# Two-layer modulated network: delta rule, differential attention, recurrence, windowed attention, FFN

A Trainium2 kernel in Tile, and a series of changes to it. Each change is traced through the code, then its result is given.

The kernel carries 768 tokens, 256 context and 512 latent, feature-major as eight [128, 768] tiles through two layers. Layer 0 combines a chunked gated delta rule with differential attention, layer 1 a linear recurrence with sliding-window attention, and an FFN follows in each layer. `wload` brings each weight block in by DMA and splits it into `hi` and `lo` parts, and `mm3` runs three matmuls per block into PSUM; VectorE, ScalarE and GpSimd do the elementwise work, and of these GpSimd does not touch PSUM. Many working tiles share the tag "s" of a slot pool, 22 slots in `sp`, while PSUM is divided among tags such as "big", "gs" and "pj". The framework derives the waits from each tile's readers and writers, and a new tile whose tag has no free slot waits until an earlier tile of that tag is released.

## The inputs

The reference program's inputs, by name, type and shape:

~~~text
x: float32 [1, 512, 1024]
c: float32 [1, 1024]
ctx: float32 [1, 256, 1024]
c_ctx: float32 [1024]
w_ada: float32 [2, 1024, 6144]
b_ada: float32 [2, 6144]
norm_mix: float32 [2, 1024]
norm_ffn: float32 [2, 1024]
ffn_w_up: float32 [2, 1024, 5632]
ffn_conv: float32 [2, 3, 5632]
ffn_w_down: float32 [2, 2816, 1024]
final_norm: float32 [1024]
ev_w_in: float32 [1, 1024, 3600]
ev_w_out: float32 [1, 1024, 1024]
diff_lambda: float32 [1, 4, 64]
diff_subln: float32 [1, 128]
gdn_conv: float32 [1, 4, 1536]
gdn_a_log: float32 [1, 2, 4]
gdn_dt_bias: float32 [1, 2, 4]
gdn_norm: float32 [1, 128]
od_w_in: float32 [1, 1024, 1792]
od_w_out: float32 [1, 1024, 1024]
lru_conv: float32 [1, 4, 512]
lru_conv_b: float32 [1, 512]
lru_wa: float32 [1, 2, 8, 64, 64]
lru_ba: float32 [1, 2, 512]
lru_wx: float32 [1, 2, 8, 64, 64]
lru_bx: float32 [1, 2, 512]
lru_lambda: float32 [1, 2, 512]
swa_sink: float32 [1, 8]
~~~

## The kernel

This version passes the check below. Parts that the changes do not touch are left out, as marked.

~~~python
import math
from contextlib import ExitStack, contextmanager
import numpy as np
import concourse.bass as bass
import concourse.tile as tile
from concourse import mybir
F32 = mybir.dt.float32
F32R = mybir.dt.float32r
BF16 = mybir.dt.bfloat16
AF = mybir.ActivationFunctionType
ALU = mybir.AluOpType
AX = mybir.AxisListType
PSUM = bass.MemoryType.PSUM
DRAM = bass.MemoryType.DRAM
P = 128
D = 1024
KT = D // P
NC = 256
NL = 512
T = NC + NL
NCH = T // P
FFN = 2816
NH = FFN // P
EPS = 1e-6
NEG = -1e30
BIG = 1024
C0 = NC
L0C = 2 * NC
_SM = {}
_NSM = 0
def _reg(name, n):
    global _NSM
    _SM[name] = (_NSM, n)
    _NSM += n
# ... lines 35 to 40 left out
_CN = {}
_NCN = 0
def _regc(name, n):
    global _NCN
    _CN[name] = (_NCN, n)
    _NCN += n
# ... lines 47 to 49 left out
def _consts():
    c = np.zeros((P, _NCN), np.float32)
    def put(n, v):
        o, w = _CN[n]
        c[:, o:o + w] = v
# ... lines 55 to 68 left out
    col = np.tile(np.arange(64, dtype=np.float32), NL // 64)
# ... lines 70 to 89 left out
HALVES = ((0, T // 2), (T // 2, T))
# ... lines 91 to 95 left out
def _fm(v):
    v = np.asarray(v).reshape(-1, P)
    return v.T
# ... lines 99 to 104 left out
    def put(n, v):
        o, w = _SM[n]
        sm[:, o:o + w] = v
# ... lines 108 to 162 left out
    def __init__(self, t):
        self.t = t
    def __getitem__(self, i):
        return self.t[i[0], i[1].start - NC:i[1].stop - NC]
class Norm:
    def __init__(self, k, xs, alloc, small=0):
        self.small = small
        self.k, self.nc, self.xs, self.alloc = k, k.nc, xs, alloc
        self.acc = alloc([P, T], F32, "acc")
        self.r = k.slot([P, T], F32, "rstd", k.sp)
# ... lines 173 to 181 left out
    def finish(self, ps, seg=(0, T), sq=None):
        sq = sq or self.sq
        if self.small:
            nc, k, (a, b) = self.nc, self.k, seg
            n = (b - a) // P
            st = k.small(n, "st")
            for i in range(n):
                t = slice(a + i * P, a + i * P + P)
                nc.tensor.matmul(ps[:, i:i + 1], self.acc[:, t], k.c("ones")[:, 0:1], start=True, stop=False)
                nc.tensor.matmul(ps[:, i:i + 1], sq[:, t], k.c("ones")[:, 0:1], start=False, stop=True)
            nc.scalar.activation(st, ps[:, 0:n], AF.Sqrt, bias=k.c("eps"), scale=1.0 / D)
            nc.vector.reciprocal(st, st)
            for i in range(n):
                o = 256 + a + i * P
                nc.tensor.matmul(ps[:, o:o + P], st[:, i:i + 1].to_broadcast([P, P]), k.c("ident"), start=True, stop=True)
            nc.scalar.activation(self.r[:, a:b], ps[:, 256 + a:256 + b], AF.Copy)
        else:
            nc, (a, b) = self.nc, seg
            for i, j in ((NC, T), (0, NC)):
                i, j = max(i, a), min(j, b)
                if i < j:
                    nc.tensor.matmul(ps[:, 256 + i:256 + j], self.k.c("ones"), self.acc[:, i:j], start=True, stop=False)
                    nc.tensor.matmul(ps[:, 256 + i:256 + j], self.k.c("ones"), sq[:, i:j], start=False, stop=True)
            self.k.rstd_from(ps[:, 256 + a:256 + b], b - a, 1.0 / D, self.r[:, a:b])
        return self.r
class K:
    def __init__(self, ctx, tc, ap, out, dbg=None):
# ... lines 209 to 217 left out
        self.cp = ctx.enter_context(tc.tile_pool(name="cp", bufs=1))
        self.wr = ctx.enter_context(tc.tile_pool(name="wr", bufs=WRAW))
        self.sp = ctx.enter_context(tc.tile_pool(name="sp", bufs=SLOTS))
        self.whl = ctx.enter_context(tc.tile_pool(name="whl", bufs=WHL))
        self.cur = self.sp
        self.smt = self.cp.tile([P, _NSM], F32, name="smt")
        self.cst = self.cp.tile([P, _NCN], F32, name="cst")
        nc.sync.dma_start(self.smt, ap["sm"])
        nc.scalar.dma_start(self.cst, ap["cst"])
    def nm(self, s):
        self.n += 1
        return f"{s}_{self.n}"
    def sm(self, name, i=None, n=1):
        o, w = _SM[name]
        return self.smt[:, o:o + w] if i is None else self.smt[:, o + i:o + i + n]
    def c(self, name):
        o, w = _CN[name]
        return self.cst[:, o:o + w]
    def slot(self, shape, dt=F32, nm="s", pool=None, **kw):
        return (pool or self.cur).tile(shape, dt, tag="s", name=self.nm(nm), **kw)
    @contextmanager
    def slots(self, nm, n):
        with self.tc.tile_pool(name=nm, bufs=n, reuse_waits="tile") as p:
# ... lines 241 to 243 left out
    def small(self, n, nm="t"):
        return self.cp.tile([P, n], F32, name=self.nm(nm))
    def big(self, nm="big", tag="big"):
        return self.pp.tile([P, BIG], F32, tag=tag, bufs=self.pcfg[tag], name=self.nm(nm))
    def sml(self, nm="sml", tag="sml"):
        return self.pp.tile([P, 512], F32, tag=tag, bufs=self.pcfg[tag], name=self.nm(nm))
    def acc(self, nm, tag="big", halves=False):
        o = P if halves else 256
        return self.big(nm, tag)[:, o:o + T]
    def gs(self, nm="gs"):
        return self.sml(nm, "gs")
    @contextmanager
    def psum(self, nm, **cfg):
        with self.tc.tile_pool(name=nm, bufs=1, space=PSUM, reuse_waits="tile") as pp:
# ... lines 258 to 262 left out
    def third(self):
        with self.tc.tile_pool(name=self.nm("whx"), bufs=2, reuse_waits="tile") as self.whx:
            yield
        self.whx = None
    def dump(self, name, t):
        if name in self.dbg:
            self.nc.sync.dma_start(self.dbg[name], t)
    def wload(self, src, nk, w=P):
        nc = self.nc
        raw = self.wr.tile([P, nk, w], F32, tag="raw", bufs=WRAW, name=self.nm("raw"))
        nc.sync.dma_start(raw, src)
        step = 4 * P // w if w >= P else nk
        his, los = [], []
        for a in range(0, nk, step):
            b = min(a + step, nk)
            self.nw += 1
            pool, n = (self.whx, 2) if self.whx and self.nw % 6 >= 4 else (self.whl, WHL)
            hi = pool.tile([P, b - a, w], F32R, tag="hi", bufs=n, name=self.nm("hi"))
            lo = pool.tile([P, b - a, w], F32R, tag="lo", bufs=n, name=self.nm("lo"))
            nc.scalar.activation(hi, raw[:, a:b], AF.Copy)
            eng = nc.gpsimd if self.lopool and self.nw % self.lopool == 0 else nc.vector
            eng.tensor_tensor(lo, raw[:, a:b], hi.bitcast(F32), op=ALU.subtract)
            his += [hi[:, i, :] for i in range(b - a)]
            los += [lo[:, i, :] for i in range(b - a)]
        return his, los
    def mm3(self, W, xs, segs):
        nc = self.nc
        hi, lo = W
        last = len(xs) - 1
        for n, (xh, xl) in enumerate(xs):
            for ps, a, b in segs:
                nc.tensor.matmul(ps, hi[n], xh[:, a:b], start=n == 0, stop=False)
                nc.tensor.matmul(ps, hi[n], xl[:, a:b], start=False, stop=False)
            for ps, a, b in segs:
                nc.tensor.matmul(ps, lo[n], xh[:, a:b], start=False, stop=n == last)
    def mm3_joint(self, Ws, pss, xs, segs):
        nc = self.nc
        last = len(xs) - 1
        for a, b in segs:
            for n, (xh, xl) in enumerate(xs):
                for (hi, lo), ps in zip(Ws, pss):
# ... lines 304 to 306 left out
                    nc.tensor.matmul(o, hi[n], xl[:, a:b], start=False, stop=n == last)
    def proj_joint(self, srcs, u, segs, nm="pj", tag="big"):
        Ws = [self.wload(src, KT) for src in srcs]
        pss = [self.acc(nm, tag) for _ in srcs]
        self.mm3_joint(Ws, pss, u, segs)
        return pss
    def segs(self, ps, lat=True, cx=True):
        if lat and cx:
            return [(ps[:, a:b], a, b) for a, b in HALVES]
        return [(ps[:, a:b], a, b) for a, b in (((NC, T),) if lat else ()) + (((0, NC),) if cx else ())]
    def split(self, y, w=T, pool=None, hpool=None, hp=0, **kw):
# ... lines 318 to 323 left out
        else:
            nc.scalar.activation(h[:, a:T], y, AF.Copy)
        nc.vector.tensor_tensor(l[:, a:T], y, h[:, a:T].bitcast(F32), op=ALU.subtract)
        return h, l
    def rstd_from(self, ps_ap, w, scale, out, lnbias=None):
        nc = self.nc
        nc.scalar.activation(out, ps_ap, AF.Ln, bias=self.c("eps"), scale=scale)
        if lnbias is None:
            nc.scalar.activation(out, out, AF.Exp, scale=-0.5)
        else:
            nc.scalar.activation(out, out, AF.Exp, scale=-0.5, bias=lnbias)
        return out
    def modulate(self, xs, A, B, r, segs=SEGS0, us=None, vp=None, mp=()):
        nc = self.nc
        for a, b in segs:
            st = 0 if a >= NC else 1
            for kt in range(KT):
                h, l = us[kt][0][:, a:b], us[kt][1][:, a:b]
                if vp is None:
                    v = self.slot([P, b - a], F32, "v")
                else:
                    v = vp.tile([P, NL], F32, tag="v", name=self.nm("v"), bufs=NV)[:, 0:b - a]
                Ak, Bk = A[st][:, kt:kt + 1], B[st][:, kt:kt + 1]
                if kt in mp:
                    nc.gpsimd.tensor_tensor(v, xs[kt][:, a:b], r[:, a:b], op=ALU.mult)
                    nc.scalar.activation(v, v, AF.Identity, bias=Bk, scale=Ak)
                    nc.scalar.activation(h, v, AF.Copy)
                    nc.gpsimd.tensor_tensor(l, v, h.bitcast(F32), op=ALU.subtract)
                    continue
                nc.vector.scalar_tensor_tensor(v, xs[kt][:, a:b], Ak, r[:, a:b], op0=ALU.mult, op1=ALU.mult)
                nc.scalar.activation(h, v, AF.Identity, bias=Bk)
                nc.vector.scalar_tensor_tensor(l, v, Bk, h.bitcast(F32), op0=ALU.add, op1=ALU.subtract)
        return us
    def useg(self, pool):
        return [(self.slot([P, T], F32R, "uh", pool), self.slot([P, T], F32R, "ul", pool)) for _ in range(KT)]
    def conv(self, ps, taps, pl, y, lat_only=False, bias=None, main=None):
        nc = self.nc
        k = len(taps)
# ... lines 362 to 376 left out
    def log1p_exp_neg_abs(self, x, n, nm):
        nc = self.nc
        t = self.slot([P, 4, n], F32, nm)
        e, z, z2, q = (t[:, i, :] for i in range(4))
        nc.vector.tensor_scalar(e, x, -1.0, None, op0=ALU.mult)
        nc.vector.tensor_tensor(e, e, x, op=ALU.min)
        nc.scalar.activation(e, e, AF.Exp)
        nc.vector.tensor_scalar(q, e, 2.0, None, op0=ALU.add)
        nc.vector.reciprocal(q, q)
        nc.vector.tensor_tensor(z, e, q, op=ALU.mult)
        nc.vector.tensor_tensor(z2, z, z, op=ALU.mult)
        nc.vector.tensor_scalar(q, z2, 2.0 / 15.0, 2.0 / 13.0, op0=ALU.mult, op1=ALU.add)
        for cf in (2.0 / 11.0, 2.0 / 9.0, 2.0 / 7.0, 2.0 / 5.0, 2.0 / 3.0, 2.0):
            nc.vector.tensor_tensor(q, q, z2, op=ALU.mult)
            nc.vector.tensor_scalar(q, q, cf, None, op0=ALU.add)
        nc.vector.tensor_tensor(q, q, z, op=ALU.mult)
        return q
    def softplus(self, x, n, nm):
        nc = self.nc
        q = self.log1p_exp_neg_abs(x, n, nm)
        nc.vector.scalar_tensor_tensor(q, x, 0.0, q, op0=ALU.max, op1=ALU.add)
        return q
    def ada_init(self):
        nc = self.nc
        self.sv = self.small(16, "sv")
        nc.scalar.activation(self.sv, self.sm("c"), AF.Tanh, scale=0.5)
        nc.vector.scalar_tensor_tensor(self.sv, self.sv, 1.0, self.sm("c"), op0=ALU.add, op1=ALU.mult)
        nc.vector.tensor_scalar(self.sv, self.sv, 0.5, None, op0=ALU.mult)
        nl = self.small(8, "nl")
        nc.vector.tensor_scalar(nl, self.sm("llam"), -1.0, None, op0=ALU.mult)
        sp = self.softplus(nl, 8, "spl")
        self.Aneg = self.small(8, "Aneg")
        nc.vector.tensor_scalar(self.Aneg, sp, -4.0, None, op0=ALU.mult)
        self.Apos = self.small(8, "Apos")
        nc.vector.tensor_scalar(self.Apos, sp, 4.0, None, op0=ALU.mult)
        self.hb = self.small(16, "hb")
        o0 = _SM["lba"][0]
        nc.vector.tensor_scalar(self.hb, self.smt[:, o0:o0 + 16], 0.5, None, op0=ALU.mult)
        self.mod = [[self.small(48, f"mod{l}{s}") for s in range(2)] for l in range(2)]
    def ada0(self, j, tag="sml"):
        nc = self.nc
        ps = self.sml("adaps", tag)
        for half in range(4):
            raw = self.adp.tile([P, 2, 512], F32, tag="raw", bufs=NAD, name=self.nm("adaw"))
            nc.sync.dma_start(raw, self.ap["ada0"][j][:, half * 2:half * 2 + 2, :])
            for k in range(2):
                kt = half * 2 + k
                nc.tensor.matmul(ps[0:2, :], self.sv[:, 2 * kt:2 * kt + 2], raw[:, k, :], start=kt == 0, stop=kt == KT - 1)
        rows = self.cp.tile([2, 512], F32, tag="rows", name=self.nm("rows"), bufs=1)
        nc.scalar.activation(rows, ps[0:2, :], AF.Copy)
        p2 = ps
        for f in range(4):
            nc.tensor.matmul(p2[:, 2 * f:2 * f + 2], rows[:, f * P:(f + 1) * P], self.c("ident")[0:2, 0:2], start=True, stop=True)
        v = p2[:, 0:8].rearrange("p (f s) -> p s f", s=2)
        for s in range(2):
            nc.vector.tensor_tensor(self.mod[0][s][:, 4 * j:4 * j + 4], v[:, s, :], self.sm("b_ada0", 4 * j, 4), op=ALU.add)
    def srow_init(self, pool, silu=True):
        nc = self.nc
        t = pool.tile([P, 3, D], F32, tag="srow", name=self.nm("srow"), bufs=1)
        self.srow, self.junk = t[:, 0:2, :], t[:, 2, :]
        nc.sync.dma_start(self.srow.rearrange("p s d -> p (s d)"), self.ap["crow"].to_broadcast([P, 2 * D]))
        if silu:
            nc.scalar.activation(self.srow, self.srow, AF.Silu)
        else:
            for s in range(2):
                nc.scalar.activation(self.junk, self.srow[:, s, :], AF.Tanh, scale=0.5)
                nc.vector.tensor_scalar(self.srow[:, s, :], self.srow[:, s, :], 0.5, None, op0=ALU.mult)
                nc.vector.scalar_tensor_tensor(self.srow[:, s, :], self.junk, 1.0, self.srow[:, s, :], op0=ALU.add, op1=ALU.mult)
    def ada_vec(self, src, l, j, streams, pool, raw=None):
        nc = self.nc
        raw = raw or self.wr.tile([P, D], F32, tag="raw", bufs=WRAW, name=self.nm("ada1w"))
# ... lines 448 to 453 left out
        elif streams == 2:
            nc.vector.scalar_tensor_tensor(junk, raw, 1.0, self.srow[:, 0, :], op0=ALU.mult, op1=ALU.mult, accum_out=col(0))
        if streams == 2 or not pool:
            i = streams - 1
            nc.vector.scalar_tensor_tensor(raw, raw, 1.0, self.srow[:, i, :], op0=ALU.mult, op1=ALU.mult, accum_out=col(i))
    def ada0_next(self, n):
        for _ in range(n):
            j = self.a0next
            self.ada_vec(self.ap["ada0t"][j - 16], 0, j, 2, True)
            self.a0next += 1
    def ada_bias(self, l, j0, j1, streams=2):
        for s in range(streams):
            m = self.mod[l][s][:, j0:j1]
            self.nc.vector.tensor_tensor(m, m, self.sm(f"b_ada{l}", j0, j1 - j0), op=ALU.add)
    def AB(self, l, m, g, streams=2):
        nc = self.nc
        A, B = [], []
        for s in range(streams):
            a = self.small(8, "A")
            nc.vector.scalar_tensor_tensor(a, self.mod[l][s][:, 8 * (m + 1):8 * (m + 2)], 1.0, self.sm(g), op0=ALU.add, op1=ALU.mult)
            A.append(a)
            B.append(self.mod[l][s][:, 8 * m:8 * (m + 1)])
        return A, B
    def loadx(self, pool=None, eng=None):
        xs = []
        for kt in range(KT):
            x = self.slot([P, T], F32, "x", pool)
            (eng or self.nc.sync).dma_start(x, self.ap["xT"][:, kt, :])
            xs.append(x)
        return xs
    def resid(self, xs, m, ps, segs, l, mi):
        nc = self.nc
        for a, b in segs:
            nc.vector.scalar_tensor_tensor(xs[m][:, a:b], ps[:, a:b],
                                           self.mod[l][0 if a >= NC else 1][:, 8 * mi + m:8 * mi + m + 1],
                                           xs[m][:, a:b], op0=ALU.mult, op1=ALU.add)
# ... lines 490 to 505 left out
    def lam_prep(self):
        nc = self.nc
        s1 = self.small(1, "s1")
        s2 = self.small(1, "s2")
        jk = self.slot([P, 64], F32, "jk")
        lv = self.sm("lamv")
        nc.vector.scalar_tensor_tensor(jk, lv[:, 0:64], 1.0, lv[:, 64:128], op0=ALU.mult, op1=ALU.mult, accum_out=s1)
        nc.vector.scalar_tensor_tensor(jk, lv[:, 128:192], 1.0, lv[:, 192:256], op0=ALU.mult, op1=ALU.mult, accum_out=s2)
        nc.scalar.activation(s1, s1, AF.Exp)
        nc.scalar.activation(s2, s2, AF.Exp)
        self.nlam = self.small(1, "nlam")
        nc.vector.tensor_tensor(self.nlam, s2, s1, op=ALU.subtract)
        lam_init = 0.8 - 0.6 * math.exp(0.0)
        nc.vector.tensor_scalar(self.nlam, self.nlam, -lam_init, None, op0=ALU.add)
        self.sg = self.small(1, "sg")
        nc.vector.tensor_scalar(self.sg, self.sm("subln"), 1.0 - lam_init, None, op0=ALU.mult)
    def attn_head(self, h, qk, Vh, o, pool, ae):
        nc = self.nc
        ident = self.c("ident")
        for (t0, nt, k1) in ((2, 2, T), (4, 2, T), (0, 2, NC)):
            nkt = k1 // P
            wts = [pool.tile([P, 3, 256], F32, tag="wT", name=self.nm("wT"), bufs=NWT) for _ in range((nkt + 2) // 3)]
            for qi in range(nt):
                qt = t0 + qi
                es = []
                st = pool.tile([P, 6], F32, tag="st", name=self.nm("st"), bufs=8)
                for m in range(2):
# ... lines 533 to 540 left out
                    e = ae.tile([P, T], F32, tag="e", name=self.nm("e"), bufs=NE)
# ... lines 542 to 558 left out
    def gdn_scalars(self, ps):
        nc = self.nc
        ab = self.slot([16, T], F32, "ab")
        nc.vector.tensor_copy(ab, ps[0:16, :])
        pt = self.gs("abT")
        for c in range(NCH):
            nc.tensor.transpose(pt[:, 16 * c:16 * c + 16], ab[:, c * P:c * P + P], self.c("ident")[0:16, 0:16])
        v = pt[:, 0:96].rearrange("p (c s m) -> p s c m", s=2, m=8)
        t = self.slot([P, 2, 48], F32, "raw")
        a, b = t[:, 0, :], t[:, 1, :]
        m = "p (c m) -> p c m"
        b3, a3 = b.rearrange(m, m=8), a.rearrange(m, m=8)
        nc.vector.tensor_scalar(b3, v[:, 0], -1.0, None, op0=ALU.mult)
        for c in range(NCH):
            nc.vector.tensor_tensor(a3[:, c], v[:, 1, c], self.sm("dtb"), op=ALU.add)
        spb = self.softplus(b, 48, "spb")
        g = self.softplus(a, 48, "spg")
        ea = self.small(8, "ea")
        nc.scalar.activation(ea, self.sm("alog"), AF.Exp)
        g3 = g.rearrange(m, m=8)
        for c in range(NCH):
            nc.vector.scalar_tensor_tensor(g3[:, c], g3[:, c], -1.0, ea, op0=ALU.mult, op1=ALU.mult)
        pg = self.gs("G")
        nc.tensor.matmul(pg[:, 0:48], self.c("trif"), g, start=True, stop=True)
        nc.tensor.matmul(pg[:, 48:96], self.c("trir"), g, start=True, stop=True)
        nc.tensor.matmul(pg[:, 96:144], self.c("ones"), g, start=True, stop=True)
        nc.tensor.matmul(pg[:, 144:192], self.c("jrev"), spb, start=True, stop=True)
        G = self.small(48, "Gt")
        G3 = G.rearrange(m, m=8)
        for d in range(2):
            nc.vector.tensor_copy(G3[:, :, 4 * d:4 * d + 4], pg[:, 48 * d:48 * d + 48].rearrange(m, m=8)[:, :, 4 * d:4 * d + 4])
        nc.vector.tensor_copy(spb.rearrange(m, m=8)[:, :, 4:8], pg[:, 144:192].rearrange(m, m=8)[:, :, 4:8])
        self.gl = self.small(48, "gl")
        nc.scalar.activation(self.gl, pg[:, 96:144], AF.Exp)
        self.kds = self.small(48, "kds")
        nc.vector.tensor_tensor(self.kds, pg[:, 96:144], G, op=ALU.subtract)
        nc.vector.tensor_tensor(self.kds, self.kds, spb, op=ALU.subtract)
        nc.scalar.activation(self.kds, self.kds, AF.Exp)
        self.neg = self.small(48, "neg")
        nc.scalar.activation(self.neg, G, AF.Exp)
        nc.vector.tensor_scalar(self.neg, self.neg, -1.0, None, op0=ALU.mult)
        self.Gb = self.small(48, "Gb")
        nc.vector.tensor_tensor(self.Gb, G, spb, op=ALU.add)
        self.nGb = self.small(48, "nGb")
        nc.vector.tensor_scalar(self.nGb, self.Gb, -1.0, None, op0=ALU.mult)
        pr = self.gs("GT")
        nc.tensor.transpose(pr[0:48, 0:P], G, self.c("ident"))
        gt = self.slot([48, P], F32, "GT")
        nc.vector.tensor_copy(gt, pr[0:48, 0:P])
        self.gdr = self.dp.tile([48, P], F32, name="gdr")
        nc.sync.dma_start(self.gdr, gt)
# ... lines 610 to 617 left out
    def chunk(self, d):
        c = self.cs[d]
        return slice(c * P, c * P + P)
    def loc(self, t, d):
        v = t[:, :, self.chunk(d)]
        return v if d == 0 else v[:, :, ::-1]
    def gdn_init(self):
        nc, gp = self.nc, self.gp
        self.S = [gp.tile([P, 4, P], F32, name=f"S{d}") for d in range(2)]
        self.XT = gp.tile([P, 8, P], F32, name="XT")
        self.X64 = gp.tile([64, 8, 64], F32, name="X64")
        nc.gpsimd.memset(self.XT.rearrange("p n t -> p (n t)"), 0.0)
        nc.gpsimd.memset(self.X64.rearrange("p n t -> p (n t)"), 0.0)
        self.LTo = gp.tile([P, 8, 32], F32, name="LTo")
        nc.gpsimd.memset(self.LTo.rearrange("p n t -> p (n t)"), 0.0)
    def gdn_prep(self, s):
        nc, gp = self.nc, self.gp
        self.cs = (s, (1, 0, 5, 4, 3, 2)[s])
        qT, kT = self.qT, self.kT
        A = gp.tile([P, 8, P], F32, tag="A", name=self.nm("A"), bufs=2)
        self.grow(A)
        kr = gp.tile([P, 4, P], F32, tag="kr", name=self.nm("kr"), bufs=2)
        nc.scalar.activation(kr, self.loc(kT, 1), AF.Copy)
        kk = lambda n: kT[:, n, self.chunk(0)] if n < 4 else kr[:, n - 4, :]
        nc.gpsimd.tensor_tensor(A, A, self.c("mbf").unsqueeze(1).to_broadcast([P, 8, P]), op=ALU.add)
        for n in range(8):
            nc.scalar.activation(A[:, n, :], A[:, n, :], AF.Exp, bias=self.col(self.nGb, n))
        LT = gp.tile([P, 8, P], F32, tag="LT", name=self.nm("LT"), bufs=2)
        fl = lambda t: t.rearrange("p h t -> p (h t)")
        for d in range(2):
            pk = self.gs("kk")
            for h in range(4):
                nc.tensor.matmul(pk[:, h * P:h * P + P], kk(4 * d + h), kk(4 * d + h), start=True, stop=True)
            nc.vector.scalar_tensor_tensor(fl(LT[:, 4 * d:4 * d + 4, :]), pk, -1.0, fl(A[:, 4 * d:4 * d + 4, :]), op0=ALU.mult, op1=ALU.mult)
        LTd = gp.tile([P, 8, 32], F32, tag="LTd", name=self.nm("LTd"), bufs=1)
        blk = lambda b: slice(32 * b, 32 * b + 32)
        for b in range(4):
            nc.scalar.activation(LTd[blk(b)], LT[blk(b), :, blk(b)], AF.Copy)
        for d in range(2):
            pq = self.gs("qk")
            ql = self.loc(qT, d)
            for h in range(4):
                nc.tensor.matmul(pq[:, h * P:h * P + P], kk(4 * d + h), ql[:, h, :], start=True, stop=True)
            Ad = A[:, 4 * d:4 * d + 4, :]
            nc.vector.tensor_tensor(fl(Ad), pq, fl(Ad), op=ALU.mult)
        self.U[s] = (self.cs, A, kr, LT)
        self.Ll[s] = LTd
    def gdn_inv(self, s):
# ... lines 666 to 669 left out
        Ll = gp.tile([P, 1056], F32, tag="Ll", name=self.nm("Ll"), bufs=1)
# ... lines 671 to 673 left out
        Xl = gp.tile([P, 288], F32, tag="Xl", name=self.nm("Xl"), bufs=1)
        nc.gpsimd.tensor_copy(Xl[:, 0:256], self.c("xinit"))
        pr = gp.tile([P, 2, 4, 16], F32, tag="pr", name=self.nm("pr"), bufs=1)
        X = Xl.rearrange("p (s x) -> p s x", s=2)[:, :, 0:128].rearrange("p s (a j) -> p s a j", j=32)
        L = Ll.rearrange("p (s x) -> p s x", s=2)
# ... lines 679 to 683 left out
        Xd = gp.tile([P, 8, 32], F32, tag="Xd", name=self.nm("Xd"), bufs=2)
        nc.vector.transpose(Xd.rearrange("p n (a g) -> p a n g", g=4), Xl[:, 0:256].rearrange("p (a b) -> p a b", b=32))
        XTd = gp.tile([P, 8, 32], F32, tag="XTd", name=self.nm("XTd"), bufs=2)
# ... lines 687 to 691 left out
        Y0 = gp.tile([P, 8, 16], F32, tag="Y0", name=self.nm("Y0"), bufs=1)
# ... lines 693 to 702 left out
    def gdn_merge(self, s):
# ... lines 704 to 713 left out
        Y = gp.tile([P, 8, 32], F32, tag="Y", name=self.nm("Y"), bufs=1)
# ... lines 715 to 734 left out
        Y2 = gp.tile([P, 8, 64], F32, tag="Y2", name=self.nm("Y2"), bufs=1)
# ... lines 736 to 743 left out
    def gdn_step(self, s):
        nc, gp = self.nc, self.gp
        self.cs, A, kr = self.U.pop(s)[:3]
        v = gp.tile([P, 2, 512], F32, tag="v", name=self.nm("v"), bufs=1)
# ... lines 748 to 752 left out
        B = gp.tile([P, 8, P], F32, tag="B", name=self.nm("B"), bufs=1)
        kd = gp.tile([P, 8, P], F32, tag="kd", name=self.nm("kd"), bufs=1)
# ... lines 755 to 780 left out
        for d in range(2):
# ... lines 782 to 784 left out
            vn[d] = gp.tile([P, 4, P], F32, tag="vn", name=self.nm("vn"), bufs=2)
# ... lines 786 to 809 left out
    def proj(self, src, u, lat=True, cx=True, nm="pj", tag="big", segs=None):
        W = self.wload(src, KT)
# ... lines 812 to 819 left out
    def gdn_proj(self, j, u, silu=True):
# ... lines 821 to 829 left out
        return y
    def gdn_qk(self, j0, dst, lnb, u):
        nc = self.nc
        ys = []
        for h in range(4):
            y = self.gdn_proj(j0 + h, u)
            ys.append(y)
            sq = self.slot([P, T], F32, "lsq")
            nc.scalar.activation(sq, y, AF.Square)
            for a, b in ((NC, T), (0, NC)):
                ps = self.gs("l2")
                nc.tensor.matmul(ps[:, 0:b - a], self.c("ones"), sq[:, a:b], start=True, stop=True)
                nc.vector.tensor_copy(dst[:, h, a:b], ps[:, 0:b - a])
        f = dst.rearrange("p h t -> p (h t)")
        self.rstd_from(f, 4 * T, 1.0, f, lnbias=lnb)
        for h in range(4):
            (nc.gpsimd if h % 2 else nc.vector).tensor_tensor(dst[:, h, :], ys[h], dst[:, h, :], op=ALU.mult)
    def gdn_v(self, h, u):
# ... lines 848 to 857 left out
        nc.sync.dma_start(self.vdr[:, :, h * P:h * P + P].rearrange("c t d -> t c d"), o)
    def rope(self, q, tmp, off=NC, eng=None):
        nc = self.nc
        lat = q[:, off:off + NL]
# ... lines 862 to 864 left out
        nc.vector.tensor_tensor(lat, lat, tmp, op=ALU.add)
    def halves(self, x, st, l, moves):
        nc = self.nc
        rows = (slice(0, 64), slice(64, P))
# ... lines 869 to 886 left out
    def attn_load(self, h, at):
# ... lines 888 to 891 left out
        for half in (up, dn):
            for src in (((q, 0), (q, 1)), ((k, 0), (k, 0)), ((k, 1), (k, 1))):
                t = at.tile([P, T], F32R, tag="qk", name=self.nm("qk"), bufs=NQK)
# ... lines 895 to 911 left out
    def ynorm(self, os, gain, at, pool, extra=None, **kw):
        nrm = at.tile([P, 2, T], F32, tag="nrm", name=self.nm("nrm"), bufs=1)
        self.headnorm(os, nrm, gain, extra)
        return [self.split(o, pool=pool, **kw) for o in os]
    def layer0_mixer(self):
        nc, tc = self.nc, self.tc
        w0 = self.ap["w0"]
        with ExitStack() as es:
            self.dp = es.enter_context(tc.tile_pool(name="dram", bufs=1, space=DRAM))
            self.vdr = self.dp.tile([NCH, P, 512], F32, name="vdr")
            self.qdr = self.dp.tile([8, 2, P, T], F32, name="qdr")
            ga = es.enter_context(tc.tile_pool(name="ga", bufs=1, reuse_waits="tile"))
            with self.psum("ps0", big=2, sml=PSML, gs=4 - PSML):
                with self.slots("p1", 20), tc.tile_pool(name="adp", bufs=NAD, reuse_waits="tile") as self.adp:
                    xs = self.loadx(eng=nc.scalar)
                    for j in ADO[0]:
                        self.ada0(j, "gs")
                    nb = Norm(self, xs, self.slot, NS[0])
                    for m in range(KT):
                        nb.add(m)
                    r = nb.finish(self.big("rms"))
                    for j in ADO[1]:
                        self.ada0(j, "gs")
                    A, B = self.AB(0, 0, "nm0")
                    u = self.modulate(xs, A, B, r, us=self.useg(self.sp), mp=MPOOL[0])
                with tc.tile_pool(name="gp", bufs=1, reuse_waits="tile") as self.gp:
                    self.qT = self.gp.tile([P, 4, T], F32, name="qT")
                    self.kT = self.gp.tile([P, 4, T], F32, name="kT")
                    self.lam_prep()
                    self.srow_init(ga, False)
                    self.a0next = 16
                    self.gdn_qk(4, self.kT, None, u)
                    psab = self.acc("ab", halves=True)
                    self.mm3(self.wload(self.ap["w0ab"], KT, 16), u, [(psab[0:16, a:b], a, b) for a, b in HALVES])
                    self.gdn_scalars(psab)
                    self.gdn_qk(0, self.qT, self.c("lnq"), u)
                    self.gdn_init()
                    self.U, self.Ll, self.seen = {}, {}, set()
                    self.gdn_prep(0)
                    self.gdn_prep(1)
# ... lines 952 to 954 left out
                    for j in range(16, 40):
                        raw = self.gp.tile([P, D], F32, tag=("v", "B", "kd")[j % 3], name=self.nm("adaw"), bufs=1)
                        self.ada_vec(self.ap["ada0t"][j - 16], 0, j, 2, True, raw)
                    self.a0next = 40
                    self.ada_bias(0, 16, 40)
                    self.O = ga.tile([P, 4, T], F32, tag="srow", name="O", bufs=1)
# ... lines 961 to 970 left out
                    V = [self.attn_v(h, u) for h in range(4)]
            with self.psum("ps1", big=3, sml=2), tc.tile_pool(name="at", bufs=1, reuse_waits="tile") as at, \
                    tc.tile_pool(name="ae", bufs=1, reuse_waits="tile") as ae:
                oa = []
                yt = lambda tag, n, pool=at: pool.tile([P, T], F32, tag=tag, name=self.nm(tag), bufs=n)
                yt2 = lambda tag: at.tile([P, 2, T], F32, tag=tag, name=self.nm(tag), bufs=1)
# ... lines 977 to 999 left out
                def out0(m, seg):
                    ps = self.proj(self.ap["w0o"][m], ya, nm="wo", segs=[seg])
                    self.resid(xs, m, ps, [seg], l=0, mi=2)
                r = self.passes(SEGS0, nb, out0, DF[0])
        return xs, r
    def passes(self, segs, nb, step, df, tag="big"):
        wait = None
        for seg in segs:
            for m in range(KT):
                step(m, seg)
                nb.add(m, seg)
                if wait and m == df:
                    nb.finish(self.big("rms", tag), *wait)
                    wait = None
            wait = seg, nb.sq
            if df < 0 or seg == segs[-1]:
                nb.finish(self.big("rms", tag), *wait)
                wait = None
        return nb.r
    def ffn(self, l, xs, r, lat_only):
        with self.psum(f"psf{l}", big=4), ExitStack() as self.ctx2:
            return self.ffn_body(l, xs, r, lat_only)
    def ffn_body(self, l, xs, r, lat_only):
        nc = self.nc
        A, B = self.AB(l, 3, f"nf{l}", streams=1 if lat_only else 2)
        sg = SEGS1 if lat_only else SEGS0
        vp = self.ctx2.enter_context(self.tc.tile_pool(name=f"vp{l}", bufs=1, reuse_waits="tile"))
        if lat_only:
            up = self.ctx2.enter_context(self.tc.tile_pool(name="u1", bufs=1, reuse_waits="tile"))
            us = [tuple(Lat(up.tile([P, NL], F32R, name=f"u1{i}{kt}")) for i in range(2)) for kt in range(KT)]
        else:
            us = self.useg(self.ctx2.enter_context(self.tc.tile_pool(name="u0", bufs=2 * KT, reuse_waits="tile")))
        self.cur = self.ctx2.enter_context(self.tc.tile_pool(name=f"sf{l}", bufs=SFF, reuse_waits="tile"))
# ... lines 1033 to 1037 left out
        def down(gi, hs, m, segs):
            g0, gn = starts[gi], groups[gi]
            W = self.wload(self.ap[f"wd{l}"][m][:, g0:g0 + gn, :], gn)
# ... lines 1041 to 1045 left out
        self.fp = self.ctx2.enter_context(self.tc.tile_pool(name=f"fp{l}", bufs=1))
# ... lines 1047 to 1049 left out
        for gi, gn in enumerate(groups):
            hs = []
            for j in range(starts[gi], starts[gi] + gn):
# ... lines 1053 to 1056 left out
                for part in range(2):
                    ps = pss[part] if j == 0 else self.proj(srcs[part], u, True, not lat_only)
                    y = self.fp.tile([P, T], F32, tag="y", name=self.nm("y"), bufs=NY)
# ... lines 1060 to 1080 left out
    def layer1_mixer(self, xs, r):
        with self.slots("sl1", SL1) as self.ul1, self.psum("psl1", pj=2, sc=1, pt=1, po=1):
            return self.layer1_body(xs, r)
    def lru(self, ct, u):
        nc, lp = self.nc, self.lp
        lw = lp.tile([P, 4, P], F32, tag="lw", name=self.nm("lw"), bufs=2)
# ... lines 1087 to 1096 left out
        else:
            nc.scalar.activation(x, ps[:, NC:T], AF.Copy)
        nc.scalar.activation(tg, x, AF.Square)
        nc.vector.tensor_scalar(tg, tg, 0.044715, 1.0, op0=ALU.mult, op1=ALU.add)
        nc.gpsimd.tensor_tensor(tg, tg, x, op=ALU.mult)
        nc.scalar.activation(tg, tg, AF.Tanh, scale=math.sqrt(2.0 / math.pi))
        nc.vector.scalar_tensor_tensor(tg, tg, 1.0, x, op0=ALU.add, op1=ALU.mult)
        aa, ww = [], []
        zz = self.lp.tile([P, 2, T], F32, tag="lz", name=self.nm("lz"), bufs=1)
        for d in range(2):
            ts = []
            for gi in range(2):
                ps = self.acc("lg", "pj", True)
                wt = lw[:, gi * 2 + d, :]
                for a, b in HALVES:
                    nc.tensor.matmul(ps[:, a:b], wt, xc[:, a:b], start=True, stop=True)
                t = self.slot([P, T], F32, "lt")
                hb = self.hb[:, 8 * gi + 4 * d + ct:8 * gi + 4 * d + ct + 1]
                nc.scalar.activation(t, ps, AF.Tanh, scale=0.5, bias=hb)
                ts.append(t)
            an, apos = self.Aneg[:, 4 * d + ct:4 * d + ct + 1], self.Apos[:, 4 * d + ct:4 * d + ct + 1]
            a = self.slot([P, T], F32, "la")
            nc.scalar.activation(a, ts[0], AF.Exp, scale=an, bias=an)
            nc.scalar.activation(ts[0], ts[0], AF.Tanh, scale=apos, bias=apos)
            z = zz[:, d, :]
            nc.gpsimd.tensor_tensor(z, a, a, op=ALU.mult)
            nc.vector.scalar_tensor_tensor(z, z, 1.0, ts[0], op0=ALU.add, op1=ALU.mult)
            nc.vector.scalar_tensor_tensor(ts[1], ts[1], 1.0, xc, op0=ALU.add, op1=ALU.mult)
            aa.append(a)
            ww.append(ts[1])
# ... lines 1127 to 1136 left out
        y = self.slot([P, NL], F32, "hl")
        nc.vector.tensor_tensor(y, ww[0][:, NC:T], ww[1][:, NC:T], op=ALU.add)
        nc.vector.scalar_tensor_tensor(y, tg, 0.5, y, op0=ALU.mult, op1=ALU.mult)
        return y
    def swa_block(self, i, qs, kk, V):
        nc, lp = self.nc, self.lp
        kst, kl = kk
        lo, hi = max(i - 1, 0), min(i + 2, 4)
        nloc = (hi - lo) * P
        nk = NC + nloc
        nkt = nk // P
        po = self.sml("po1", "po")
        rs = lp.tile([P, 2, 8], F32, tag="rs1", name=self.nm("rs1"), bufs=2)
        for kv in range(2):
            ks = slice(64 * kv, 64 * kv + 64)
            for g in range(4):
                hd = kv * 4 + g
                ps = self.big("sc1", "sc")
                lq = qs[kv][:, g, i * P:i * P + P]
                cols = ((256, 0, NC), (512, NC + lo * P, NC + hi * P))
                for o, a, b in cols:
                    nc.tensor.matmul(ps[:, o:o + b - a], lq, kst[kv][:, a:b], start=True, stop=False)
                for o, a, b in cols:
                    nc.tensor.matmul(ps[:, o:o + b - a], lq, kl[kv][:, a:b], start=False, stop=o == 256)
                ms = [j for j in range(lo, hi) if j != i]
                for j in ms:
                    nc.tensor.matmul(ps[:, 512 + (j - lo) * P:512 + (j - lo + 1) * P], self.mk[:, 0, :],
                                     self.mk[:, 1 if j < i else 2, :], start=False, stop=j == ms[-1])
                nc.vector.tensor_copy(ps[:, 256 + nk:257 + nk], self.sm("sink", hd))
                st = lp.tile([P, 1], F32, tag="st1", name=self.nm("st1"), bufs=8)
                nc.vector.reduce_max(st[:, 0:1], ps[:, 256:257 + nk], axis=AX.X, negate=True)
                e = lp.tile([P, 641], F32, tag="e1", name=self.nm("e1"), bufs=2)
                nc.scalar.activation(e[:, 0:nk + 1], ps[:, 256:257 + nk], AF.Exp, bias=st[:, 0:1], accum_out=rs[:, 0, 2 * g + kv:2 * g + kv + 1])
                pT = lp.tile([P, 5, P], F32, tag="pT1", name=self.nm("pT1"), bufs=NPT)
                for g0 in range(0, nkt, 4):
                    gn = min(4, nkt - g0)
                    pt = self.sml("pT1p", "pt")
                    for j in range(gn):
                        nc.tensor.transpose(pt[:, j * P:j * P + P], e[:, (g0 + j) * P:(g0 + j + 1) * P], self.c("ident"))
                    nc.scalar.activation(pT[:, g0:g0 + gn, :], pt[:, 0:gn * P].rearrange("p (a b) -> p a b", a=gn), AF.Copy)
                o = (2 * g + kv) * 64
                for kt in range(nkt):
                    vt = kt if kt < 2 else 2 + lo + kt - 2
                    nc.tensor.matmul(po[:, o:o + 64], pT[:, kt, :], V[:, vt, ks], start=kt == 0, stop=kt == nkt - 1)
        nc.vector.reciprocal(rs[:, 1, :], rs[:, 0, :])
        ot = lp.tile([P, 8, 64], F32, tag="ot1", name=self.nm("ot1"), bufs=1)
        nc.vector.tensor_tensor(ot, po.rearrange("p (a b) -> p a b", a=8), rs[:, 1, :].unsqueeze(2).to_broadcast([P, 8, 64]), op=ALU.mult)
        pt = self.sml("oT1", "pt")
        of = ot.rearrange("p a b -> p (a b)")
        for g in range(4):
            nc.tensor.transpose(pt[:, g * P:g * P + P], of[:, g * P:g * P + P], self.c("ident"))
        h, l = (q[:, :, i * P:i * P + P] for q in qs)
        pt = pt.rearrange("p (g t) -> p g t", g=4)
        nc.scalar.activation(h, pt, AF.Copy)
        nc.vector.tensor_tensor(l, pt, h.bitcast(F32), op=ALU.subtract)
    def out1(self, xs, m, k, ys, segs):
        W = self.wload(self.ap["w1o"][m][:, k:k + 4, :], 4)
        ps = self.acc("wo1", "pj")
        self.mm3(W, ys, [(ps[:, a:b], a, b) for a, b in segs])
        self.resid(xs, m, ps, segs, l=1, mi=2)
    def layer1_body(self, xs, r):
        nc, tc = self.nc, self.tc
        A, B = self.AB(1, 0, "nm1")
        self.cur = self.sp
        w1 = self.ap["w1"]
        with tc.tile_pool(name="l1", bufs=1, reuse_waits="tile") as lp:
            self.lp = lp
            self.mk = lp.tile([P, 3, P], BF16, name="mk")
            for i, nme in enumerate(("ident", "mbf", "mbr")):
                nc.gpsimd.tensor_copy(self.mk[:, i, :], self.c(nme))
            u = self.modulate(xs, A, B, r, us=self.useg(self.ul1), mp=MPOOL[2])
            V = self.slot([P, NCH, P], F32, "V1")
# ... lines 1209 to 1225 left out
            qs = [lp.tile([P, 4, NL], F32R, name=f"q1{i}") for i in range(2)]
# ... lines 1227 to 1269 left out
SLOTS = 22
NV = 2
AD0 = 1
AD1 = 7
OH = 0
GATES = ((0, 1), (2, 3), (), ())
NQK = 8
NE = 5
NWT = 3
ADS = 2
DF = (-1, -1, 1, 2)
LO = (0, 0)
QO = (0, 1, 2, 3)
RE = (1, 1)
HE = (lambda nc: nc.vector, lambda nc: nc.vector)
HQ = lambda nc: nc.gpsimd
NAD = 6
ADO = ((), (2, 3, 0, 1))
YS = ((0, 1, 2, 3), ())
FPOOL = (2, 5, 7)
NPT = 3
NS = (0, 0, 0, 1, 1)
PSML = 1
LOPOOL = 3
SFF = 7
SL1 = 17
NY = 4
WRAW = 3
WHL = 4
MPOOL = ((2, 5), (2, 5), (2, 5), (2, 5))
def build(tc, ap, out, dbg=None):
    with ExitStack() as ctx:
        K(ctx, tc, ap, out, dbg).run()
def kernel(**inputs):
# ... lines 1304 to 1307 left out
    ap = {k[3:]: nc.dram_tensor(k, v.shape, mybir.dt.from_np(v.dtype), kind="ExternalInput").ap() for k, v in arrays.items()}
    out = nc.dram_tensor("out_0_dram", (P, KT, NL), F32, kind="ExternalOutput").ap()
# ... lines 1310 to 1315 left out
~~~

## The check

Each version is built for the chip and then run in the instruction-level simulator with its race detector on. The run must end, and the outputs must be finite and agree with the reference within bounds. A version can fail by a data race (a PSUM bank conflict among them), a semaphore race, a deadlock, NaN or inf, wrong values, a read of memory that it has not written, or a refusal by the build. The simulator fills memory that was never written with NaN and refuses most reads of bytes that still belong to an earlier tile. Tile gives a tile its slot at its first write; tiles of one tag take their slots in the order in which the code first writes them, while other ready work may be reordered; a deadlock over slots is found when the kernel is built.

## Change 1, to the kernel above

~~~diff
--- before.py
+++ after.py
@@ -333,7 +333,7 @@
         else:
             nc.scalar.activation(out, out, AF.Exp, scale=-0.5, bias=lnbias)
         return out
-    def modulate(self, xs, A, B, r, segs=SEGS0, us=None, vp=None, mp=()):
+    def modulate(self, xs, A, B, r, segs=SEGS0, us=None, vp=None, mp=(), kts=range(KT)):
         nc = self.nc
         for a, b in segs:
             st = 0 if a >= NC else 1
@@ -391,11 +391,12 @@
             nc.vector.tensor_scalar(q, q, cf, None, op0=ALU.add)
         nc.vector.tensor_tensor(q, q, z, op=ALU.mult)
         return q
-    def softplus(self, x, n, nm):
+    def softplus(self, x, n, nm, out=None):
         nc = self.nc
         q = self.log1p_exp_neg_abs(x, n, nm)
-        nc.vector.scalar_tensor_tensor(q, x, 0.0, q, op0=ALU.max, op1=ALU.add)
-        return q
+        out = q if out is None else out
+        nc.vector.scalar_tensor_tensor(out, x, 0.0, q, op0=ALU.max, op1=ALU.add)
+        return out
     def ada_init(self):
         nc = self.nc
         self.sv = self.small(16, "sv")
@@ -421,13 +422,10 @@
             nc.sync.dma_start(raw, self.ap["ada0"][j][:, half * 2:half * 2 + 2, :])
             for k in range(2):
                 kt = half * 2 + k
-                nc.tensor.matmul(ps[0:2, :], self.sv[:, 2 * kt:2 * kt + 2], raw[:, k, :], start=kt == 0, stop=kt == KT - 1)
-        rows = self.cp.tile([2, 512], F32, tag="rows", name=self.nm("rows"), bufs=1)
-        nc.scalar.activation(rows, ps[0:2, :], AF.Copy)
-        p2 = ps
-        for f in range(4):
-            nc.tensor.matmul(p2[:, 2 * f:2 * f + 2], rows[:, f * P:(f + 1) * P], self.c("ident")[0:2, 0:2], start=True, stop=True)
-        v = p2[:, 0:8].rearrange("p (f s) -> p s f", s=2)
+                for f in range(4):
+                    nc.tensor.matmul(ps[:, 2 * f:2 * f + 2], raw[:, k, f * P:f * P + P], self.sv[:, 2 * kt:2 * kt + 2],
+                                     start=kt == 0 and f == 0, stop=kt == KT - 1 and f == 3, skip_group_check=True)
+        v = ps[:, 0:8].rearrange("p (f s) -> p s f", s=2)
         for s in range(2):
             nc.vector.tensor_tensor(self.mod[0][s][:, 4 * j:4 * j + 4], v[:, s, :], self.sm("b_ada0", 4 * j, 4), op=ALU.add)
     def srow_init(self, pool, silu=True):
@@ -465,12 +463,13 @@
         for s in range(streams):
             m = self.mod[l][s][:, j0:j1]
             self.nc.vector.tensor_tensor(m, m, self.sm(f"b_ada{l}", j0, j1 - j0), op=ALU.add)
-    def AB(self, l, m, g, streams=2):
+    def AB(self, l, m, g, streams=2, part=None):
         nc = self.nc
         A, B = [], []
         for s in range(streams):
             a = self.small(8, "A")
-            nc.vector.scalar_tensor_tensor(a, self.mod[l][s][:, 8 * (m + 1):8 * (m + 2)], 1.0, self.sm(g), op0=ALU.add, op1=ALU.mult)
+            k = slice(0, 8) if part is None else slice(4 * part, 4 * part + 4)
+            nc.vector.scalar_tensor_tensor(a[:, k], self.mod[l][s][:, 8 * (m + 1):8 * (m + 2)][:, k], 1.0, self.sm(g)[:, k], op0=ALU.add, op1=ALU.mult)
             A.append(a)
             B.append(self.mod[l][s][:, 8 * m:8 * (m + 1)])
         return A, B
@@ -571,13 +570,17 @@
         nc.vector.tensor_scalar(b3, v[:, 0], -1.0, None, op0=ALU.mult)
         for c in range(NCH):
             nc.vector.tensor_tensor(a3[:, c], v[:, 1, c], self.sm("dtb"), op=ALU.add)
-        spb = self.softplus(b, 48, "spb")
-        g = self.softplus(a, 48, "spg")
+        spb = self.softplus(b, 48, "spb", self.small(48, "spbo"))
+        g = self.softplus(a, 48, "spg", self.small(48, "spgo"))
         ea = self.small(8, "ea")
         nc.scalar.activation(ea, self.sm("alog"), AF.Exp)
         g3 = g.rearrange(m, m=8)
         for c in range(NCH):
             nc.vector.scalar_tensor_tensor(g3[:, c], g3[:, c], -1.0, ea, op0=ALU.mult, op1=ALU.mult)
+        return g, spb
+    def gdn_decay(self, g, spb):
+        nc = self.nc
+        m = "p (c m) -> p c m"
         pg = self.gs("G")
         nc.tensor.matmul(pg[:, 0:48], self.c("trif"), g, start=True, stop=True)
         nc.tensor.matmul(pg[:, 48:96], self.c("trir"), g, start=True, stop=True)
@@ -932,19 +935,21 @@
                     r = nb.finish(self.big("rms"))
                     for j in ADO[1]:
                         self.ada0(j, "gs")
-                    A, B = self.AB(0, 0, "nm0")
-                    u = self.modulate(xs, A, B, r, us=self.useg(self.sp), mp=MPOOL[0])
+                    u = self.useg(self.sp)
+                    for i in range(2):
+                        self.modulate(xs, *self.AB(0, 0, "nm0", part=i), r, us=u, mp=MPOOL[0], kts=range(4 * i, 4 * i + 4))
                 with tc.tile_pool(name="gp", bufs=1, reuse_waits="tile") as self.gp:
                     self.qT = self.gp.tile([P, 4, T], F32, name="qT")
                     self.kT = self.gp.tile([P, 4, T], F32, name="kT")
                     self.lam_prep()
+                    self.gdn_qk(4, self.kT, None, u)
                     self.srow_init(ga, False)
                     self.a0next = 16
-                    self.gdn_qk(4, self.kT, None, u)
                     psab = self.acc("ab", halves=True)
                     self.mm3(self.wload(self.ap["w0ab"], KT, 16), u, [(psab[0:16, a:b], a, b) for a, b in HALVES])
-                    self.gdn_scalars(psab)
+                    dec = self.gdn_scalars(psab)
                     self.gdn_qk(0, self.qT, self.c("lnq"), u)
+                    self.gdn_decay(*dec)
                     self.gdn_init()
                     self.U, self.Ll, self.seen = {}, {}, set()
                     self.gdn_prep(0)
@@ -1284,7 +1289,7 @@
 HE = (lambda nc: nc.vector, lambda nc: nc.vector)
 HQ = lambda nc: nc.gpsimd
 NAD = 6
-ADO = ((), (2, 3, 0, 1))
+ADO = ((), (2, 0, 3, 1))
 YS = ((0, 1, 2, 3), ())
 FPOOL = (2, 5, 7)
 NPT = 3
~~~

The change accumulates `ada0` columns directly in `ps`, calls `AB` and `modulate` per half, puts the softplus outputs in `small` tiles, and moves the decay part of `gdn_scalars` into `gdn_decay`. Two things are to be checked: whether `spbo` and `spgo` hold their values through the second `gdn_qk`, and whether each `modulate` call reads only columns of `A` that its `AB` call has written.

`small` takes each tile from `cp` under a fresh name, so `spbo` and `spgo` lie outside the "s" slots. `softplus` writes them and the `g3` loop finishes `g`. The tiles that `gdn_qk` requests through `slot` and `gs` come from `sp` and from PSUM, and its results go to `self.qT`. Both values reach `gdn_decay` whole.

With `part=0`, `AB` allots `a` with 8 columns and writes only `a[:, k]`, where `k` is `slice(0, 4)`. The signature of `modulate` gains `kts=range(KT)` and the caller passes `kts=range(4 * i, 4 * i + 4)`, but the loop in the body still reads `for kt in range(KT):`. In the first call `kt` therefore runs on to 7. At `kt` = 4, which is not in `MPOOL[0]`, `scalar_tensor_tensor` on VectorE takes `Ak`, column 4 of `A[st]`. No instruction writes columns 4 to 7 of that tile, because the `AB` call with `part=1` allots new ones.

The second call has the mirrored fault on columns 0 to 3, but it stands later in the code. A chip would also compute `u` from unset scales.

Verdict: it reads memory that it has not written, or goes out of bounds.

Result: the version read memory that it had not written, or went out of bounds.

~~~text
RuntimeError: Attempt to read data for sbuf tensor A_65_360 (id: 67) accessed memory that's uninitialized
~~~

## Change 2, to the kernel above

~~~diff
--- before.py
+++ after.py
@@ -421,13 +421,10 @@
             nc.sync.dma_start(raw, self.ap["ada0"][j][:, half * 2:half * 2 + 2, :])
             for k in range(2):
                 kt = half * 2 + k
-                nc.tensor.matmul(ps[0:2, :], self.sv[:, 2 * kt:2 * kt + 2], raw[:, k, :], start=kt == 0, stop=kt == KT - 1)
-        rows = self.cp.tile([2, 512], F32, tag="rows", name=self.nm("rows"), bufs=1)
-        nc.scalar.activation(rows, ps[0:2, :], AF.Copy)
-        p2 = ps
-        for f in range(4):
-            nc.tensor.matmul(p2[:, 2 * f:2 * f + 2], rows[:, f * P:(f + 1) * P], self.c("ident")[0:2, 0:2], start=True, stop=True)
-        v = p2[:, 0:8].rearrange("p (f s) -> p s f", s=2)
+                for f in range(4):
+                    nc.tensor.matmul(ps[:, 2 * f:2 * f + 2], raw[:, k, f * P:f * P + P], self.sv[:, 2 * kt:2 * kt + 2],
+                                     start=kt == 0 and f == 0, stop=kt == KT - 1 and f == 3, skip_group_check=True)
+        v = ps[:, 0:8].rearrange("p (f s) -> p s f", s=2)
         for s in range(2):
             nc.vector.tensor_tensor(self.mod[0][s][:, 4 * j:4 * j + 4], v[:, s, :], self.sm("b_ada0", 4 * j, 4), op=ALU.add)
     def srow_init(self, pool, silu=True):
~~~

The change swaps the matmul operands in `ada0`, so that modulation columns accumulate in `ps[:, 0:8]` without the `rows` copy and the second set of matmuls. Two things are to be checked: whether the four column groups interleaved in one PSUM bank accumulate correctly with `start` set on the first matmul only, and whether the columns of `ps` match the `(f s)` order in which `v` reads them.

`ps` is `[P, 512]` in F32, 2 KiB per partition, so it owns one whole bank. Into it go 4 x 2 x 4 = 32 matmuls, each writing all 128 partitions of columns `2 * f:2 * f + 2`. `start` is true only for `kt` = 0, `f` = 0, the first in the code, and the framework keeps matmuls into one bank of a tile in code order on TensorE's queue, so it also runs first. The PSUM page of the Trainium skill states that such a matmul clears the written-bits of the bank over the quadrants it writes, here all four, and that one without the flag overwrites where the bit is clear and adds where it is set. Groups `f` = 1 to 3 thus overwrite at `kt` = 0, and all four add for `kt` = 1 to 7. The columns are disjoint and no later `start` clears them.

A matmul gives `lhsT.T @ rhs`. With `raw[:, k, f * P:f * P + P]` stationary and `self.sv[:, 2 * kt:2 * kt + 2]` moving, partition m of column `2 * f + s` holds output feature `f * P + m` of stream s. `"p (f s) -> p s f"` makes `v[:, s, f]` exactly that column, and the add stores it in `mod[0][s]` column `4 * j + f`. The add depends on all 32 writers.

Verdict: it passes the check.

Result: the version passed the check.

## Change 3, to the kernel above

~~~diff
--- before.py
+++ after.py
@@ -1106,13 +1106,13 @@
         for d in range(2):
             ts = []
             for gi in range(2):
-                ps = self.acc("lg", "pj", True)
+                ps = self.big("lg", "pj")
                 wt = lw[:, gi * 2 + d, :]
-                for a, b in HALVES:
-                    nc.tensor.matmul(ps[:, a:b], wt, xc[:, a:b], start=True, stop=True)
+                nc.tensor.matmul(ps[:, 512:1024], wt, xc[:, NC:T], start=True, stop=True)
+                nc.tensor.matmul(ps[:, 256:512], wt, xc[:, 0:NC], start=True, stop=True)
                 t = self.slot([P, T], F32, "lt")
                 hb = self.hb[:, 8 * gi + 4 * d + ct:8 * gi + 4 * d + ct + 1]
-                nc.scalar.activation(t, ps, AF.Tanh, scale=0.5, bias=hb)
+                nc.scalar.activation(t, ps[:, 256:1024], AF.Tanh, scale=0.5, bias=hb)
                 ts.append(t)
             an, apos = self.Aneg[:, 4 * d + ct:4 * d + ct + 1], self.Apos[:, 4 * d + ct:4 * d + ct + 1]
             a = self.slot([P, T], F32, "la")
@@ -1146,9 +1146,9 @@
         nk = NC + nloc
         nkt = nk // P
         po = self.sml("po1", "po")
-        rs = lp.tile([P, 2, 8], F32, tag="rs1", name=self.nm("rs1"), bufs=2)
         for kv in range(2):
             ks = slice(64 * kv, 64 * kv + 64)
+            pT = [lp.tile([P, 512], F32, tag="pT1", name=self.nm("pT1"), bufs=7) for _ in range(nkt)]
             for g in range(4):
                 hd = kv * 4 + g
                 ps = self.big("sc1", "sc")
@@ -1163,36 +1163,30 @@
                     nc.tensor.matmul(ps[:, 512 + (j - lo) * P:512 + (j - lo + 1) * P], self.mk[:, 0, :],
                                      self.mk[:, 1 if j < i else 2, :], start=False, stop=j == ms[-1])
                 nc.vector.tensor_copy(ps[:, 256 + nk:257 + nk], self.sm("sink", hd))
-                st = lp.tile([P, 1], F32, tag="st1", name=self.nm("st1"), bufs=8)
+                st = lp.tile([P, 3], F32, tag="st1", name=self.nm("st1"), bufs=8)
                 nc.vector.reduce_max(st[:, 0:1], ps[:, 256:257 + nk], axis=AX.X, negate=True)
                 e = lp.tile([P, 641], F32, tag="e1", name=self.nm("e1"), bufs=2)
-                nc.scalar.activation(e[:, 0:nk + 1], ps[:, 256:257 + nk], AF.Exp, bias=st[:, 0:1], accum_out=rs[:, 0, 2 * g + kv:2 * g + kv + 1])
-                pT = lp.tile([P, 5, P], F32, tag="pT1", name=self.nm("pT1"), bufs=NPT)
+                nc.scalar.activation(e[:, 0:nk + 1], ps[:, 256:257 + nk], AF.Exp, bias=st[:, 0:1], accum_out=st[:, 1:2])
+                nc.vector.reciprocal(st[:, 2:3], st[:, 1:2])
+                nc.vector.tensor_scalar(e[:, 0:nk], e[:, 0:nk], st[:, 2:3], None, op0=ALU.mult)
                 for g0 in range(0, nkt, 4):
                     gn = min(4, nkt - g0)
                     pt = self.sml("pT1p", "pt")
                     for j in range(gn):
                         nc.tensor.transpose(pt[:, j * P:j * P + P], e[:, (g0 + j) * P:(g0 + j + 1) * P], self.c("ident"))
-                    nc.scalar.activation(pT[:, g0:g0 + gn, :], pt[:, 0:gn * P].rearrange("p (a b) -> p a b", a=gn), AF.Copy)
-                o = (2 * g + kv) * 64
-                for kt in range(nkt):
-                    vt = kt if kt < 2 else 2 + lo + kt - 2
-                    nc.tensor.matmul(po[:, o:o + 64], pT[:, kt, :], V[:, vt, ks], start=kt == 0, stop=kt == nkt - 1)
-        nc.vector.reciprocal(rs[:, 1, :], rs[:, 0, :])
-        ot = lp.tile([P, 8, 64], F32, tag="ot1", name=self.nm("ot1"), bufs=1)
-        nc.vector.tensor_tensor(ot, po.rearrange("p (a b) -> p a b", a=8), rs[:, 1, :].unsqueeze(2).to_broadcast([P, 8, 64]), op=ALU.mult)
-        pt = self.sml("oT1", "pt")
-        of = ot.rearrange("p a b -> p (a b)")
-        for g in range(4):
-            nc.tensor.transpose(pt[:, g * P:g * P + P], of[:, g * P:g * P + P], self.c("ident"))
+                    for j in range(gn):
+                        nc.scalar.activation(pT[g0 + j][:, g * P:g * P + P], pt[:, j * P:j * P + P], AF.Copy)
+            for kt in range(nkt):
+                vt = kt if kt < 2 else 2 + lo + kt - 2
+                nc.tensor.matmul(po[ks, :], V[:, vt, ks], pT[kt], start=kt == 0, stop=kt == nkt - 1)
         h, l = (q[:, :, i * P:i * P + P] for q in qs)
-        pt = pt.rearrange("p (g t) -> p g t", g=4)
-        nc.scalar.activation(h, pt, AF.Copy)
-        nc.vector.tensor_tensor(l, pt, h.bitcast(F32), op=ALU.subtract)
+        po = po.rearrange("p (g t) -> p g t", g=4)
+        nc.scalar.activation(h, po, AF.Copy)
+        nc.vector.tensor_tensor(l, po, h.bitcast(F32), op=ALU.subtract)
     def out1(self, xs, m, k, ys, segs):
         W = self.wload(self.ap["w1o"][m][:, k:k + 4, :], 4)
-        ps = self.acc("wo1", "pj")
-        self.mm3(W, ys, [(ps[:, a:b], a, b) for a, b in segs])
+        ps = self.big("wo1", "pj")
+        self.mm3(W, ys, [(ps[:, 256 + a:256 + b], a, b) for a, b in segs])
         self.resid(xs, m, ps, segs, l=1, mi=2)
     def layer1_body(self, xs, r):
         nc, tc = self.nc, self.tc
~~~

The change replaces `acc` by `big` with explicit offsets in `lru` and `out1`, and makes `swa_block` normalise `e` before transposing and write `po` already transposed, with one `pT` tile per key block. Two things are to be checked: whether seven "pT1" slots suffice for the `pT` tiles live across `kv`, and whether `resid` reads the columns of `ps` that `mm3` writes in `out1`.

`nkt` is 4 for `i` = 0 and 3, and 5 for `i` = 1 and 2. Tiles of one `kv` are read only by the `po` matmuls of that `kv`, which follow its fourth `g` and need no later "pT1" tile. With 7 slots, two or three tiles of the next `kv` can be written early and the rest wait for those matmuls, so this place holds. The two `kv` groups start in `po[0:64]` and `po[64:128]`, different quadrants, which the PSUM page of the Trainium skill treats as independent.

In `out1`, `ps` is now the whole `[P, BIG]` tile, and `mm3` writes `ps[:, 256 + a:256 + b]`. The call `self.resid(xs, m, ps, segs, l=1, mi=2)` is unchanged, and `resid` reads `ps[:, a:b]`. For the latent segment, a = 256 and b = 768, the matmuls write columns 512 to 1023 and the read covers 256 to 767.

With that segment alone, columns 256 to 511 have no writer in this `wo1` tile; with the context segment too, the read of columns 0 to 255 would have none. "pj" has two slots, which `lru` used for `lg`, and `lg` wrote columns 256 to 1023. `resid` therefore reads bytes that still belong to an `lg` tile, and even its remaining columns are shifted by 256.

Verdict: it reads memory that it has not written, or goes out of bounds.

Result: the version read memory that it had not written, or went out of bounds.

~~~text
RuntimeError: Attempt to read data for psum tensor wo1_2071_13084 (id: 536) accessed memory that's potentially conflicting with
  - lg_2060_13049 (line 247, 
~~~
